# A change to a kernel

A Trainium2 kernel in raw Bass. Each change is traced through the code before it is run; then its result is given, and at the end why.

## The inputs

From the reference program:

~~~python
D_MODEL = 1024
BATCH = 1
SEQ = 512
DEPTH = 2
HEAD_DIM = 64
NSA_HEADS = 8
NSA_KV_GROUPS = 1
NSA_HPG = NSA_HEADS // NSA_KV_GROUPS
SB_HEADS = 4
SB_HEAD_DIM = 128
ROPE_THETA = 500000.0
ROT_DIM = HEAD_DIM // 4
CMP_BLOCK = 32
CMP_STRIDE = 16
CMP_HIDDEN = 256
SEL_BLOCK = 64
SEL_TOP_N = 8
WINDOW = 512
Q_BLOCK = 128
D_FF = 4 * D_MODEL
RMS_EPS = 1e-6
NSA_W = NSA_HEADS * HEAD_DIM
KV_W = NSA_KV_GROUPS * HEAD_DIM
SB_W = SB_HEADS * SB_HEAD_DIM
IN_W = NSA_W + 6 * KV_W + 3 * NSA_HEADS + 3 * SB_W + 2 * D_MODEL
GRID_W = 64
CTX_LEN = 256
N_MIXERS = 2
D_FF_2 = 4 * D_MODEL
N_MOD = 6
NORM_EPS = 1e-6
MLA_HEADS = 8
MLA_NOPE = 128
MLA_ROPE = 64
MLA_V = 128
MLA_Q_RANK = 384
MLA_KV_RANK = 256
ROPE_BASE = 10000.0
GLA_HEADS = 4
GLA_DK = D_MODEL // 2 // GLA_HEADS
GLA_DV = D_MODEL // GLA_HEADS
GLA_GATE_RANK = 16
GLA_TAU = 16.0
GLA_CHUNK = 64
_drawn_inputs = setup_inputs
def setup_inputs(seed=0):
    out = dict(first_inputs(seed))
    for name, value in second_inputs(seed + 1).items():
        if name != "x":
            out[name + "_2"] = value
    return out
def setup_inputs(seed=0):
    import zlib
    import numpy as np
    out = dict(_drawn_inputs(seed))
    spreads = {}
    factors = {'ctx_2': 2.671,
     'norm_g_2': 5.792,
     'mla_g_q_2': 8.0,
     'mla_g_kv_2': 8.0,
     'gla_b_gate_2': 6.349,
     'gla_g_o_2': 8.0}
    for name, (base, spread) in spreads.items():
        noise = np.random.default_rng([zlib.crc32(name.encode()), seed]).standard_normal(out[name].shape)
        drawn = base * np.exp(spread * noise) if base else spread * noise
        out[name] = jnp.asarray(drawn.astype(out[name].dtype))
    for name, factor in factors.items():
        out[name] = (out[name] * factor).astype(out[name].dtype)
    return out
~~~

## The kernel

This version passes the check below. Parts that the changes do not touch are left out, as marked.

~~~python
from contextlib import ExitStack, contextmanager
import numpy as np
import concourse.bass as bass
from concourse import mybir
F32 = mybir.dt.float32
F32R = mybir.dt.float32r
I32 = mybir.dt.int32
U32 = mybir.dt.uint32
ALU = mybir.AluOpType
ACT = mybir.ActivationFunctionType
AX_X = mybir.AxisListType.X
P = 128
D = 1024
KT = D // P
# ... lines 15 to 32 left out
FF_GROUPS = 8
# ... lines 34 to 36 left out
U_ADA = 24
ADA_W = U_ADA * 256 // FF_GROUPS
ADA_C = ADA_W // P
# ... lines 40 to 103 left out
def split_lo(dve, k, n, width=UNIT, it=0, per=0):
    dve.wait_ge(k.w_hi, n + 1 + per * it)
    dve.tensor_tensor(k.wlo[:, slot(k, n), 0:width], k.raw[:, n % 2, 0:width],
                      k.whi[:, slot(k, n), 0:width].bitcast(F32), ALU.subtract).then_inc(k.w_lo, 1)
def unit_ready(pe, k, n, it=0, per=0):
# ... lines 109 to 114 left out
        last = pe.matmul(out, wlo, xhi, start=False, stop=stop)
# ... lines 116 to 127 left out
        last = mm3(pe, outs, whi, wlo, xs, i == 0, i == len(w_tiles) - 1)
# ... lines 129 to 138 left out
class Norm:
    NAMES = ("squared", "summed", "root", "column", "inverse", "spread", "gathered")
    def __init__(self, k, name, src, kt, tok, bank, it=0, sems=None, adds=None):
        self.k, self.src, self.kt, self.tok, self.bank, self.it = k, src, kt, tok, bank, it
# ... lines 143 to 146 left out
        self.squared, self.summed, self.root, self.column, self.inverse, self.spread, self.gathered = self.sems
        self.sums = self.rb = k.ps[:, bank * 512:bank * 512 + tok]
        self.stat, self.nst = k.ps[:, 3584:3584 + self.nt], k.nst
    def at(self, it):
        return Norm(self.k, self.name, self.src, self.kt, self.tok, self.bank, it, self.sems)
    def act_square(self, act, t):
        k, tok = self.k, self.tok
        if t >= 2:
            act.wait_ge(self.summed, t - 1 + self.kt * self.it)
# ... lines 156 to 159 left out
    def act_root(self, act):
        act.wait_ge(self.summed, self.adds * (self.it + 1))
        act.activation(self.k.root[:, 0:self.tok], self.sums[0:1, :], ACT.Sqrt,
                       bias=self.k.c["eps"][0:1, 0:1]).then_inc(self.root, 1)
    def act_root_columns(self, act):
        act.wait_ge(self.summed, self.adds * (self.it + 1))
        act.activation(self.k.root_cols[:, 0:self.nt], self.stat, ACT.Sqrt,
                       bias=self.k.c["eps"][:, 0:1]).then_inc(self.column, 1)
    def act_all(self, act, before=None):
# ... lines 169 to 175 left out
    def pe_add(self, pe, t):
# ... lines 177 to 181 left out
        last.then_inc(self.summed, 1)
# ... lines 183 to 198 left out
    def act_square_cols(self, act, i, t, c0, w):
        k = self.k
        if i >= 2:
            act.wait_ge(self.summed, i - 1)
        act.activation(k.sqt[:, i % 2, c0:c0 + w], self.src[:, t, c0:c0 + w], ACT.Square,
                       scale=float((self.kt * P) ** -0.5)).then_inc(self.squared, 1)
    def pe_add_cols(self, pe, i, t, c0, w):
        k = self.k
        pe.wait_ge(self.squared, i + 1)
        pe.matmul(self.sums[:, c0:c0 + w], k.c["ones"], k.sqt[:, i % 2, c0:c0 + w],
                  start=t == 0, stop=t == self.kt - 1).then_inc(self.summed, 1)
    def act_context_first(self, act, before=None):
# ... lines 211 to 229 left out
    def pe_column_sums(self, pe):
# ... lines 231 to 234 left out
        last.then_inc(self.summed, self.adds)
    def pe_all(self, pe, before=5):
# ... lines 237 to 266 left out
class Normed:
    def __init__(self, k, name, norm, hi, lo, parts):
        self.k, self.norm, self.hi, self.lo, self.parts = k, norm, hi, lo, parts
        self.scaled, self.hi_done, self.lo_done = [k.sem(f"{name}_{s}") for s in ("scaled", "hi_done", "lo_done")]
    def dve(self, dve):
# ... lines 272 to 274 left out
        def lo(t):
            dve.wait_ge(self.hi_done, np_ * (t + 1))
            for c0, w, scale, shift in self.parts:
                src = k.sqt[:, t % 2, c0:c0 + w]
                hi = self.hi[:, t, c0:c0 + w].bitcast(F32)
                dst = self.lo[:, t, c0:c0 + w]
                if shift is None:
                    dve.tensor_tensor(dst, src, hi, ALU.subtract).then_inc(self.lo_done, 1)
                else:
                    dve.scalar_tensor_tensor(dst, src, shift[:, t:t + 1], hi, ALU.add,
                                             ALU.subtract).then_inc(self.lo_done, 1)
        for t in range(kt):
            if t >= 2:
                dve.wait_ge(self.lo_done, np_ * (t - 1))
            for c0, w, scale, shift in self.parts:
                dve.scalar_tensor_tensor(k.sqt[:, t % 2, c0:c0 + w], n.src[:, t, c0:c0 + w],
                                         scale[:, t:t + 1], n.rb[:, c0:c0 + w], ALU.mult,
                                         ALU.mult).then_inc(self.scaled, 1)
# ... lines 293 to 295 left out
    def act(self, act):
        k, n = self.k, self.norm
        np_ = len(self.parts)
        for t in range(n.kt):
            act.wait_ge(self.scaled, np_ * (t + 1))
# ... lines 301 to 305 left out
class Residual:
    def __init__(self, k, name, norm, x, parts):
        self.k, self.norm, self.x, self.parts = k, norm, x, parts
        self.scaled, self.even, self.odd = [k.sem(f"{name}_{s}") for s in ("scaled", "even", "odd")]
    def add(self, e, t, sem):
        n = self.norm
        e.wait_ge(self.scaled, len(self.parts) * (t + 1))
        e.tensor_tensor(self.x[:, t, 0:n.tok], self.x[:, t, 0:n.tok], n.src[:, t, 0:n.tok], ALU.add).then_inc(sem, 1)
    def dve(self, dve):
        n = self.norm
        for t in range(n.kt):
            for c0, w, scale in self.parts:
                dve.scalar_tensor_tensor(n.src[:, t, c0:c0 + w], n.src[:, t, c0:c0 + w], scale[:, t:t + 1],
                                         n.rb[:, c0:c0 + w], ALU.mult, ALU.mult).then_inc(self.scaled, 1)
# ... lines 320 to 326 left out
class Seam:
# ... lines 328 to 428 left out
    def dve_scale(self, dve, p, t):
# ... lines 430 to 432 left out
        dve.scalar_tensor_tensor(self.y[:, t, c], self.y[:, t, c], self.parts[p][0][:, t:t + 1], self.rows_bank(p),
                                 ALU.mult, ALU.mult).then_inc(self.s["scaled"], 1)
    def add(self, e, p, t, sem):
        c = self.cols(p)
        e.wait_ge(self.s["scaled"], KT * p + t + 1)
# ... lines 438 to 451 left out
    def dve_h_lo(self, dve, p, t):
        c, shift = self.cols(p), self.parts[p][2]
        dve.wait_ge(self.s["h_hi"], KT * p + t + 1)
        src, hi, lo = self.buffer(t, c), self.k.hhi[:, t, c].bitcast(F32), self.k.hlo[:, t, c]
        if shift is None:
            dve.tensor_tensor(lo, src, hi, ALU.subtract).then_inc(self.s["h_lo"], 1)
        else:
            dve.scalar_tensor_tensor(lo, src, shift[:, t:t + 1], hi, ALU.add, ALU.subtract).then_inc(self.s["h_lo"], 1)
class ProjectHead:
# ... lines 461 to 519 left out
    def first_weights(self, u, i, m):
        k = self.k
        a = i * 256 + m * P
        hi, lo = self.early if u == 0 else (k.whi[:, slot(k, self.n0 + 5), :], k.wlo[:, slot(k, self.n0 + 5), :])
        return hi[:, a:a + P], lo[:, a:a + P]
    def act(self, act):
        k, n0, seam = self.k, self.n0, self.seam
        def take(p, j):
# ... lines 528 to 534 left out
            act.activation(dst, src, ACT.Copy).then_inc(self.taken, 1)
# ... lines 536 to 544 left out
        for j in range(4, KT):
            take(0, j)
            if j == 5:
                n = n0 + 4
                act.wait_ge(k.w_loaded[n % 2], 16 * (n // 2 + 1))
                act.activation(self.early[0], k.raw[:, n % 2, :], ACT.Copy).then_inc(k.w_hi, 1)
# ... lines 551 to 568 left out
    def dve(self, dve):
# ... lines 570 to 576 left out
        for j in range(4, KT):
            seam.dve_gather(dve, 0, j)
            if j == 5:
                n = n0 + 4
                dve.wait_ge(k.w_hi, n + 1)
                dve.tensor_tensor(self.early[1], k.raw[:, n % 2, :], self.early[0].bitcast(F32),
                                  ALU.subtract).then_inc(k.w_lo, 1)
# ... lines 584 to 795 left out
def stage_compress(nc, k, b):
# ... lines 797 to 803 left out
    with nc.Block() as block:
# ... lines 805 to 845 left out
        def _(act):
# ... lines 847 to 849 left out
            for br in range(2):
                act.activation(b.ks_hi[:, br, :], b.kr[:, br, :], ACT.Copy, scale=K_SCALE).then_inc(k_hi, 1)
            act.activation(b.vhi, b.v, ACT.Copy).then_inc(v_hi, 1)
            act.activation(b.identr, k.c["ident"], ACT.Copy)
            act.activation(b.causalr, k.c["causal"], ACT.Copy)
            gelu_row(0)
            for h in range(HEADS):
                own, _ = head_rows(h)
                act.activation(b.qs[own, h, :], b.qr[own, h // 2, :], ACT.Copy).then_inc(q_hi, 1)
            gelu_row(1)
            for c in range(2):
                act.wait_ge(turned, c + 1)
                src = k.ps[:, 1024 + 512 * c:1024 + 512 * c + 2 * NCP].rearrange("p (h c) -> p h c", c=NCP)
                act.activation(b.hid[:, c, :, 0:NC], src[:, :, 0:NC], ACT.Copy).then_inc(copied, 1)
            act.wait_ge(outs_ready, 1)
            act.activation(b.kc[:, 0:NC], k.ps[:, 2048:2048 + NC], ACT.Copy)
            act.wait_ge(outs_ready, 2)
            act.activation(b.vc[0:NC, :], k.ps[0:NC, 2560:2560 + 64], ACT.Copy)
def stage_cmp_attention(nc, k, b):
    scored, masked, expd, probs, flipped, chain = (
        k.sem(f"ca_{s}") for s in ("scored", "masked", "exp", "probs", "flipped", "chain"))
    with nc.Block() as block:
# ... lines 872 to 887 left out
        def _(dve):
# ... lines 889 to 895 left out
            def bias_max(half):
# ... lines 897 to 907 left out
                dve.tensor_tensor(s, s, top.unsqueeze(3).to_broadcast([P, 2, HEADS, NC]), ALU.subtract).then_inc(masked, 1)
# ... lines 909 to 926 left out
        def _(act):
            def copy(t):
                act.wait_ge(flipped, t + 1)
                for g in range(2):
                    a = t * 512 + 2048 * g
                    act.activation(b.pct[0:NC, 4 * g:4 * g + 4, t * P:(t + 1) * P],
                                   k.ps[0:NC, a:a + 512].rearrange("p (h q) -> p h q", q=P), ACT.Copy)
# ... lines 934 to 939 left out
def stage_causal_attention(nc, k, b):
    names = ("scored", "maxed", "expd", "inverted", "scaled", "flipped", "pt_hi", "pt_lo", "summed", "hi_done", "lo_done")
# ... lines 942 to 955 left out
    with nc.Block() as block:
        @block.tensor
        def _(pe):
# ... lines 959 to 968 left out
            def flips(i):
                u, h, br, t = at_step(i)
                pe.wait_ge(s["scaled"], i + 1)
# ... lines 972 to 977 left out
            def values(u, part):
                h, br, j = u // 2, u % 2, QT - 1 - part
                bank = VALUES + (h % 2) * 512
                if br == 0 and part == 0:
# ... lines 982 to 984 left out
                if part == 0:
                    pe.wait_ge(s["pt_lo"], QT * (u + 1))
                out = k.ps[0:64, bank + j * P:bank + 512]
                hi, lo = b.pt[u % 2]
                vhi, vlo = b.vhi[:, j, 64 * br:64 * br + 64], b.vlo[:, j, 64 * br:64 * br + 64]
                pe.matmul(out, vhi, hi[:, j, j * P:SEQ], start=False, stop=True, skip_group_check=True)
                pe.matmul(out, vlo, hi[:, j, j * P:SEQ], start=False, stop=True, skip_group_check=True)
                last = pe.matmul(out, vhi, lo[:, j, j * P:SEQ], start=False, stop=True,
                                 skip_group_check=True)
                if j == 0:
                    last.then_inc(s["summed"], 1)
# ... lines 996 to 1006 left out
        def _(dve):
# ... lines 1008 to 1015 left out
            def low(i):
                u, h, br, t = at_step(i)
                w = (t + 1) * P
                hi, lo = (x[:, 0:t + 1, t * P:w] for x in b.pt[u % 2])
                dve.wait_ge(s["pt_hi"], i + 1)
                dve.tensor_tensor(lo, flip_tile(i, w).rearrange("p (j q) -> p j q", q=P), hi.bitcast(F32),
                                  ALU.subtract).then_inc(s["pt_lo"], 1)
            def head_low(h):
                bank, rows = VALUES + (h % 2) * 512, slice(64 * (h % 2), 64 * (h % 2) + 64)
                dve.wait_ge(s["hi_done"], h + 1)
                dve.tensor_tensor(b.onlo[rows, h // 2, :], k.ps[0:64, bank:bank + 512], b.onhi[rows, h // 2, :].bitcast(F32),
                                  ALU.subtract).then_inc(s["lo_done"], 1)
# ... lines 1028 to 1041 left out
        def _(pool):
            for i in range(STEPS):
# ... lines 1044 to 1046 left out
                pool.tensor_scalar(p, p, stat(i, 2), b.gate[:, t, 3 * h + 1 + br:3 * h + 2 + br], ALU.mult,
                                   ALU.mult).then_inc(s["scaled"], 1)
        @block.scalar
        def _(act):
# ... lines 1051 to 1058 left out
            def high(i):
# ... lines 1060 to 1062 left out
                if u >= 2:
                    act.wait_ge(s["summed"], u - 1)
                act.activation(b.pt[u % 2][0][:, 0:t + 1, t * P:w], flip_tile(i, w).rearrange("p (j q) -> p j q", q=P),
                               ACT.Copy).then_inc(s["pt_hi"], 1)
            def head_high(h):
                bank, rows = VALUES + (h % 2) * 512, slice(64 * (h % 2), 64 * (h % 2) + 64)
                act.wait_ge(s["summed"], 2 * h + 2)
                act.activation(b.onhi[rows, h // 2, :], k.ps[0:64, bank:bank + 512], ACT.Copy).then_inc(s["hi_done"], 1)
# ... lines 1071 to 1079 left out
def stage_stick_breaking(nc, k, b, stream, n0):
    names = ("zeroed", "staged", "scored", "absd", "expd", "logd", "soft", "totals", "weighed", "weights", "values", "summed", "hi_done",
# ... lines 1082 to 1085 left out
    with nc.Block() as block:
# ... lines 1087 to 1111 left out
        def head(pe, it, last_head):
# ... lines 1113 to 1130 left out
            last.then_inc(s["summed"], 1)
# ... lines 1132 to 1146 left out
        def _(dve):
            for it in range(SBH):
# ... lines 1149 to 1154 left out
                if it == 0:
# ... lines 1156 to 1158 left out
                    dve.tensor_tensor(b.early_lo, k.raw[:, n0 % 2, :], b.early_hi.bitcast(F32),
                                      ALU.subtract).then_inc(k.w_lo, 1)
                dve.wait_ge(s["summed"], it + 1)
                dve.tensor_copy(b.oshi[:, it, :], k.ps[:, 2048:2560]).then_inc(s["hi_done"], 1)
                dve.wait_ge(s["hi_done"], it + 1)
                dve.tensor_tensor(b.oslo[:, it, :], k.ps[:, 2048:2560], b.oshi[:, it, :].bitcast(F32),
                                  ALU.subtract).then_inc(s["lo_done"], 1)
        def stage_keys(act, H):
            act.activation(b.kst, b.sbk[:, H, :], ACT.Copy).then_inc(s["staged"], 1)
        def head_a(act, it, last_head):
# ... lines 1169 to 1183 left out
            act.wait_ge(s["summed"], it)
# ... lines 1185 to 1194 left out
def stage_merge(nc, k, b, stream, n0):
    names = ("ready", "taken_a", "taken_v", "gates", "part", "mixed", "hi_done", "lo_done")
# ... lines 1197 to 1199 left out
    with nc.Block() as block:
# ... lines 1201 to 1205 left out
        def _(pe):
            keep_busy(pe, k, 13)
            for it in range(TURNS):
                for pr in range(PAIRS):
                    for u in range(0 if it or pr else 1, 3):
                        n = n0 + 3 * pr + u
                        unit_ready(pe, k, n, it, per)
                        for g in range(2 if u == 2 else 1):
                            for m in range(2):
# ... lines 1215 to 1227 left out
                                elif g == 0:
# ... lines 1229 to 1236 left out
        def _(act):
            split_hi(act, k, n0 + 1)
            def turn(it, last_turn):
                for pr in range(PAIRS):
                    base = PAIRS * it + pr
                    for u in range(3):
# ... lines 1243 to 1253 left out
                        else:
                            for m in range(2):
                                act.wait_ge(s["mixed"], 2 * base + m + 1)
                                act.activation(b.mhi[:, 4 * it + 2 * pr + m, :], b.mt[:, m, :],
                                               ACT.Copy).then_inc(s["hi_done"], 1)
# ... lines 1259 to 1264 left out
        def _(dve):
            split_lo(dve, k, n0 + 1)
            def turn(it, last_turn):
                for pr in range(PAIRS):
                    base = PAIRS * it + pr
                    for u in range(3):
                        if u == 2:
# ... lines 1272 to 1276 left out
                            for m in range(2):
                                dve.wait_ge(s["ready"], 8 * base + 5 + m)
                                dve.wait_ge(s["taken_v"], 4 * base + 2)
                                dve.tensor_tensor(b.mt[:, m, :], k.ps[:, (6 + m) * 512:(7 + m) * 512], b.gt[:, 2 + m, :],
                                                  ALU.mult).then_inc(s["part"], 1)
                            for m in range(2):
                                dve.wait_ge(s["part"], 2 * base + m + 1)
                                dve.tensor_tensor(b.mt[:, m, :], b.mt[:, m, :], b.gt[:, m, :],
                                                  ALU.add).then_inc(s["mixed"], 1)
                            for m in range(2):
                                dve.wait_ge(s["hi_done"], 2 * base + m + 1)
                                i = 4 * it + 2 * pr + m
                                dve.tensor_tensor(b.mlo[:, i, :], b.mt[:, m, :], b.mhi[:, i, :].bitcast(F32),
                                                  ALU.subtract).then_inc(s["lo_done"], 1)
# ... lines 1291 to 1294 left out
            for it in range(TURNS):
                turn(it, it == TURNS - 1)
    return n0 + UNITS_MERGE
def stage_mlp(nc, k, name, stream, n0, y, hid_hi, hid_lo, tok, post, pre, last_unit, y_norm, head=None,
              ada=None):
    names = ("ready", "relu", "squared", "hid_hi", "hid_lo", "added")
# ... lines 1301 to 1307 stand in the diff
        res = Residual(k, f"{name}_r", n_post, k.x, post)
        n_pre = Norm(k, f"{name}_q", k.x, KT, tok, 5)
        normed = Normed(k, f"{name}_h", n_pre, k.hhi, k.hlo, pre)
    ring = 4
    T1, T2 = 4, KT
    last_u = n0 + UNITS_FF
    squares = (k.acc, k.diag)
    with nc.Block() as block:
        @block.sync
        def _(sp):
            def load_rows(it, j):
                sp.dma_start(ada.raw[j], ada.src(KT * it + j)).then_inc(loaded[j], 16)
# ... lines 1320 to 1323 left out
            if ada:
# ... lines 1325 to 1329 left out
            with sp.Fori(0, FF_GROUPS - 1) as it:
                for u in range(4, 6):
                    load_unit(sp, k, n0 + u, stream(n0 + u + 4 * it), it=it, per=4)
                if ada:
                    for j in range(KT):
                        sp.wait_ge(m["latent"], KT * it + j + 1)
                        sp.wait_ge(m["scaled"], KT * it + j + 1)
# ... lines 1337 to 1342 left out
        def _(pool):
# ... lines 1344 to 1347 left out
            if ada:
                with pool.Fori(0, FF_GROUPS) as it:
                    for j in range(1, KT):
                        pool.wait_ge(m["scaled"], KT * it + j + 1)
                        if j >= 2:
                            pool.wait_ge(m["context"], (KT - 1) * it + j - 1)
                        pool.tensor_tensor(ada.context, ada.context, ada.scaled[:, j % 2, :], ALU.add).then_inc(m["context"], 1)
        @block.tensor
        def _(pe):
            if head is None:
                n_post.pe_all(pe)
                n_pre.pe_all(pe, 9)
                unit_ready(pe, k, n0)
                first_tiles(pe, k, n0, 256, 2, tok, lambda i: normed.pe_wait(pe, i), s["ready"])
            else:
                head.pe(pe, s["ready"])
# ... lines 1364 to 1375 stand in the diff
                for j in range((2 if head is None else T1) if first else 0, T1 + T2):
                    u = j // 2 if j < T1 else 2 + (j - T1) // 4
                    n = n0 + u
                    if j in (0, 2, 4, 8):
                        unit_ready(pe, k, n, it, 4)
                    if j < T1:
                        if not first:
                            pe.wait_ge(s["added"], T2 * it - (T1 - 1 - j))
                    elif j < 2 * T1:
                        pe.wait_ge(s["relu"], T1 * it + (j - T1) + 1)
                    else:
                        pe.wait_ge(s["added"], T2 * it + j - 2 * T1 + 1)
                    _, outs = tile_out(k, j % ring, tok)
                    if j < T1:
                        last = dense_tile(pe, k, outs, unit_tiles(k, n, 0, KT, 256, j % 2), k.hhi, k.hlo, tok)
                    elif j == T1:
                        dense_tile(pe, k, outs, unit_tiles(k, n, 0, 4, 512, 0), hid_hi, hid_lo, tok,
                                   lambda i: pe.wait_ge(s["hid_lo"], T1 * it + i + 1), range(3))
                        first_outs = outs
                        continue
                    elif j == T1 + 1:
                        dense_tile(pe, k, outs, unit_tiles(k, n, 0, 4, 512, 1), hid_hi, hid_lo, tok, None, range(3))
                        pe.wait_ge(s["hid_lo"], T1 * it + T1)
# ... lines 1399 to 1401 left out
                    elif ada and j == T1 + T2 - 1:
# ... lines 1403 to 1406 left out
                    else:
                        last = dense_tile(pe, k, outs, unit_tiles(k, n, 0, 4, 512, (j - T1) % 4), hid_hi, hid_lo, tok)
                    last.then_inc(s["ready"], 1)
                if last_group:
                    if ada:
                        pe.wait_ge(m["out"], FF_GROUPS)
                    y_norm.pe_sum(pe)
            group(0, True)
            with pe.Fori(1, FF_GROUPS - 1) as it:
                group(it, False)
            group(FF_GROUPS - 1, False, True)
        @block.scalar
        def _(act):
# ... lines 1420 to 1426 left out
            def scale_rows(it, j):
                act.wait_ge(loaded[j], 16 * (it + 1))
                if j >= 3:
                    act.wait_ge(m["context"], (KT - 1) * it + j - 2)
                dst = ada.scaled[:, j % 2, :] if j else ada.context
                act.activation(dst, ada.raw[j], ACT.Copy, scale=k.cv[:, j, 1:2]).then_inc(m["scaled"], 1)
            def group(it, last_group):
                def hidden_hi(j):
                    act.wait_ge(s["relu"], T1 * it + j + 1)
                    act.activation(hid_hi[:, j, 0:tok], k.sqt[:, j % 2, 0:tok], ACT.Square).then_inc(s["hid_hi"], 1)
                for j in range(T1):
                    act.wait_ge(s["ready"], (T1 + T2) * it + j + 1)
                    base, _ = tile_out(k, j % ring, tok)
                    if j >= 2:
                        act.wait_ge(s["hid_lo"], T1 * it + j - 1)
                    act.activation(k.sqt[:, j % 2, 0:tok], k.ps[:, base:base + tok], ACT.Relu).then_inc(s["relu"], 1)
                    hidden_hi(j)
                    if j % 2:
                        split_hi(act, k, n0 + j // 2 + 2, (s["ready"], (T1 + T2) * it + j + 1), it=it, per=4)
                    if ada and j < 3:
                        scale_rows(it, j)
                if ada:
                    for j in range(3, KT):
# ... lines 1450 to 1468 stand in the diff
                y_norm.act_square_behind(act, t)
        @block.vector
        def _(dve):
            if head is None:
                n_post.dve_all(dve)
# ... lines 1474 to 1479 left out
            def latent_rows(it, j):
                dve.wait_ge(loaded[j], 16 * (it + 1))
                if j:
                    dve.wait_ge(m["latent"], KT * it + j)
                    dve.scalar_tensor_tensor(ada.latent, ada.raw[j], k.cv[:, j, 0:1], ada.latent, ALU.mult,
                                             ALU.add).then_inc(m["latent"], 1)
# ... lines 1486 to 1491 stand in the diff
                    relu, sq = k.sqt[:, j % 2, 0:tok], squares[j % 2][:, 0:tok]
                    dve.tensor_tensor(sq, relu, relu, ALU.mult).then_inc(s["squared"], 1)
                    dve.wait_ge(s["squared"], T1 * it + j + 1)
                    dve.wait_ge(s["hid_hi"], T1 * it + j + 1)
                    dve.tensor_tensor(hid_lo[:, j, 0:tok], sq, hid_hi[:, j, 0:tok].bitcast(F32),
                                      ALU.subtract).then_inc(s["hid_lo"], 1)
                    if j % 2:
                        split_lo(dve, k, n0 + j // 2 + 2, it=it, per=4)
                    if ada:
                        latent_rows(it, j)
                for j in range(T2):
                    dve.wait_ge(s["ready"], (T1 + T2) * it + T1 + j + 1)
                    base, _ = tile_out(k, (T1 + j) % ring, tok)
                    src = k.ps[:, base:base + tok]
                    if first:
                        dve.tensor_copy(y[:, j, 0:tok], src).then_inc(s["added"], 1)
                    else:
# ... lines 1509 to 1514 stand in the diff
                        y_norm.dve_gather(dve, j - 1)
                if last_group:
                    y_norm.dve_gather(dve, T2 - 1)
            group(0, True, False)
            with dve.Fori(1, FF_GROUPS - 1) as it:
                group(it, False, False)
            group(FF_GROUPS - 1, False, True)
    k.turned_from = NEVER
    return last_u
def stage_residual(nc, k, name, y, tok, post, norm, next_norm=None, next_unit=None, prefetch=None, reset=None, units=(), store=None):
    res = Residual(k, f"{name}_r", norm, k.x, post)
    with nc.Block() as block:
# ... lines 1527 to 1539 left out
        def _(pe):
# ... lines 1541 to 1543 left out
            elif next_norm is not None:
                next_norm.pe_all(pe)
        @block.scalar
        def _(act):
# ... lines 1548 to 1552 left out
            elif next_norm is not None:
# ... lines 1554 to 1571 left out
def stage_rope_tables(nc, k, b, positions, inv_freq, inputs, norm, stream):
# ... lines 1573 to 1578 left out
    with nc.Block() as block:
# ... lines 1580 to 1623 left out
        def _(act):
            act.wait_ge(x_loaded, 32)
            for t in range(KT):
                if t == 2:
                    act.wait_ge(sined, 1)
                    act.activation(b.sin, b.sin, ACT.Sin)
                    act.activation(b.cos, b.cos, ACT.Sin)
                norm.act_square_behind(act, t)
# ... lines 1632 to 1637 stand in the diff
U_GLA = 4
UNITS_2 = U_DOWN + 1 + MH + 4 + UNITS_FF + U_GATE + U_GLA * GH + UNITS_FF
MLA_SCALE = float(192 ** -0.5)
def modulation(dve, k, b):
    biased, scales = k.sem("mod_biased"), k.sem("mod_scales")
    dve.tensor_tensor(b.mod, b.mod, b.ada_b.unsqueeze(3).to_broadcast([P, ADA_TURNS, KT, 2]),
# ... lines 1644 to 1651 left out
def parts_of(b, layer, norm, tok, shift=None):
    out = []
    for v, (c0, w) in enumerate(((0, SEQ), (SEQ, CTX))):
        if c0 < tok:
            part = (c0, w, b.sc[:, 4 * layer + norm, :, v])
            out.append(part if shift is None else part + (b.mod[:, 6 * layer + shift, :, v],))
    return out
def stage_norm_dense(nc, k, name, stream, n0, n_units, width, cols, out, tok, parts, norm, split=0, after=2, before=None, beyond=0):
# ... lines 1660 to 1662 left out
    with nc.Block() as block:
# ... lines 1664 to 1691 left out
        def _(act):
            normed.act(act)
            for j in range(n_units * per):
                act.wait_ge(ready, j + 1)
                base, _ = tile_out(k, j % ring, tok)
                act.activation(out[:, j, 0:tok], k.ps[:, base:base + tok], ACT.Copy).then_inc(taken, 1)
# ... lines 1698 to 1700 left out
def mla_weights_hi(act, k, b, n):
    act.wait_ge(k.w_loaded[n % 2], 16 * (n // 2 + 1))
    act.activation(b.mwhi, b.mraw, ACT.Copy).then_inc(k.w_hi, 1)
def mla_weights_lo(dve, k, b, n):
    dve.wait_ge(k.w_hi, n + 1)
    dve.tensor_tensor(b.mwlo, b.mraw, b.mwhi.bitcast(F32), ALU.subtract).then_inc(k.w_lo, 1)
def stage_values(nc, k, b, down, stream, n0):
# ... lines 1708 to 1718 left out
    with nc.Block() as block:
# ... lines 1720 to 1762 left out
        def _(act):
            def values(first, last):
                for j in range(first, last):
                    t, g = outs[j]
                    act.wait_ge(ready, j + 1)
                    act.activation(heads_of(k.hhi, t, g), psum_tile(j).rearrange("p (h d) -> p h d", d=P), ACT.Copy,
# ... lines 1769 to 1772 left out
            for i in range(2):
                act.activation(b.raw_hi[:, i, :], ckv[:, i, :], ACT.Copy, scale=b.g_kv[:, i:i + 1]).then_inc(raw_hi, 1)
# ... lines 1775 to 1786 left out
            for rows in (low, high):
                act.activation(b.kr_hi[rows, :], by_cos, ACT.Copy, scale=MLA_SCALE).then_inc(rounded, 1)
# ... lines 1789 to 1793 left out
        def _(dve):
            def values(first, last):
                for j in range(first, last):
                    t, g = outs[j]
                    dve.wait_ge(hi_done, j + 1)
                    dve.scalar_tensor_tensor(heads_of(k.hlo, t, g), psum_tile(j).rearrange("p (h d) -> p h d", d=P),
                                             kv.nst[:, t:t + 1], heads_of(k.hhi, t, g).bitcast(F32), ALU.mult,
                                             ALU.subtract).then_inc(taken, 1)
            kv.dve_gather(dve, 1)
            for i in range(2):
                dve.wait_ge(raw_hi, i + 1)
                dve.scalar_tensor_tensor(b.raw_lo[:, i, :], ckv[:, i, :], b.g_kv[:, i:i + 1], b.raw_hi[:, i, :].bitcast(F32),
                                         ALU.mult, ALU.subtract).then_inc(raw_lo, 1)
# ... lines 1807 to 1812 left out
            dve.wait_ge(q.summed, 3)
# ... lines 1814 to 1816 left out
            for rows in (low, high):
                dve.scalar_tensor_tensor(b.kr_lo[rows, :], by_cos, MLA_SCALE, b.kr_hi[low, :].bitcast(F32),
                                         ALU.mult, ALU.subtract)
# ... lines 1820 to 1826 left out
def stage_latent_attention(nc, k, b, stream, n0):
    names = ("projected", "scored", "maxed", "expd", "inverted", "scaled", "flipped", "pt_hi", "pt_lo", "summed", "hi_done",
             "lo_done", "taken_hi", "taken_lo", "rope_cos", "rope_added", "rope_hi", "rope_lo")
    s = {n: k.sem(f"la_{n}") for n in names}
    U = TOK // P
# ... lines 1832 to 1873 left out
    def turned(i):
        _, w = keys(i % U)
        cols = slice((i % 2) * P, (i % 2) * P + P)
        hi, lo = b.pt[(i // 2) % 2]
        return (k.ps[:, FLIPS:FLIPS + w].rearrange("p (j q) -> p j q", q=P), hi[:, 0:w // P, cols], lo[:, 0:w // P, cols])
    with nc.Block() as block:
# ... lines 1880 to 1890 left out
        def _(pe):
# ... lines 1892 to 1916 left out
            def flips(i):
                pe.wait_ge(s["scaled"], i + 1)
# ... lines 1919 to 1924 left out
            def values(h, pair):
                k0, w = keys(2 * pair)
                hi, lo = b.pt[(U // 2 * h + pair) % 2]
# ... lines 1928 to 1932 left out
                for j in range(n):
                    t = k0 // P + j
                    vhi, vlo = k.hhi[:, h, t * P:(t + 1) * P], k.hlo[:, h, t * P:(t + 1) * P]
                    pe.matmul(out, vhi, hi[:, j, :], start=j == 0, stop=False)
                    pe.matmul(out, vhi, lo[:, j, :], start=False, stop=False)
                    last = pe.matmul(out, vlo, hi[:, j, :], start=False, stop=j == n - 1)
                last.then_inc(s["summed"], 1)
# ... lines 1940 to 1957 left out
        def _(dve):
# ... lines 1959 to 1963 left out
            def take(h, what):
                qn_hi, qn_lo, kn_hi, kn_lo, qr = b.sets[h % 2]
                src = slot_tile((h, what), 0, TOK)
                if what == "qn":
                    dve.wait_ge(s["taken_hi"], 2 * h + 1)
                    dve.tensor_tensor(qn_lo, src, qn_hi.bitcast(F32), ALU.subtract).then_inc(s["taken_lo"], 1)
                elif what == "kn":
                    dve.wait_ge(s["taken_hi"], 2 * h + 2)
                    dve.scalar_tensor_tensor(kn_lo, src, MLA_SCALE, kn_hi.bitcast(F32), ALU.mult,
                                             ALU.subtract).then_inc(s["taken_lo"], 1)
# ... lines 1974 to 1982 left out
            def rope_low(h):
                qr = b.sets[h % 2][4]
                dve.wait_ge(s["rope_hi"], h + 1)
                dve.tensor_tensor(qr[HIGH, :], b.by_cos, qr[LOW, :].bitcast(F32), ALU.subtract).then_inc(s["rope_lo"], 1)
# ... lines 1987 to 1989 left out
            def low(i):
                src, hi, lo = turned(i)
                dve.wait_ge(s["pt_hi"], i + 1)
                dve.tensor_tensor(lo, src, hi.bitcast(F32), ALU.subtract).then_inc(s["pt_lo"], 1)
            def out_low(h):
                dve.wait_ge(s["hi_done"], h + 1)
                dve.tensor_tensor(k.hlo[:, h, :], k.ps[:, VALUES:VALUES + TOK], k.hhi[:, h, :].bitcast(F32),
                                  ALU.subtract).then_inc(s["lo_done"], 1)
# ... lines 1998 to 2025 left out
        def _(pool):
            for i in range(STEPS):
                p = probs(i)
                pool.wait_ge(s["inverted"], i + 1)
                pool.tensor_scalar(p, p, stat(i, 2), k.c["ones"][:, 0:1], ALU.mult, ALU.mult).then_inc(s["scaled"], 1)
        @block.scalar
        def _(act):
# ... lines 2033 to 2035 left out
            def take(h, what):
                qn_hi, qn_lo, kn_hi, kn_lo, qr = b.sets[h % 2]
                src = slot_tile((h, what), 0, TOK)
                if what == "qn":
                    act.wait_ge(s["projected"], 3 * h + 2)
                    act.activation(qn_hi, src, ACT.Copy).then_inc(s["taken_hi"], 1)
                elif what == "kn":
                    act.wait_ge(s["projected"], 3 * h + 3)
                    act.activation(kn_hi, src, ACT.Copy, scale=MLA_SCALE).then_inc(s["taken_hi"], 1)
            def rope_high(h):
                qr = b.sets[h % 2][4]
                act.wait_ge(s["rope_added"], h + 1)
                act.activation(qr[LOW, :], b.by_cos, ACT.Copy).then_inc(s["rope_hi"], 1)
# ... lines 2049 to 2055 left out
            def high(i):
                src, hi, lo = turned(i)
                act.wait_ge(s["flipped"], i + 1)
                if i % 2 == 0 and i >= 4:
                    act.wait_ge(s["summed"], i // 2 - 1)
                act.activation(hi, src, ACT.Copy).then_inc(s["pt_hi"], 1)
            def out_high(h):
                act.wait_ge(s["summed"], 3 * h + 3)
                act.activation(k.hhi[:, h, :], k.ps[:, VALUES:VALUES + TOK], ACT.Copy).then_inc(s["hi_done"], 1)
# ... lines 2065 to 2088 left out
def stage_gla(nc, k, b, a, stream, n0, normed):
# ... lines 2090 to 2107 left out
    QK0, V, R, NEXT = n0 + 1, n0 + 2, n0 + 3, n0 + 4
# ... lines 2109 to 2116 left out
    with nc.Block() as block:
# ... lines 2118 to 2137 left out
        def turn_p(pe, it, last_turn):
# ... lines 2139 to 2208 left out
            last.then_inc(s["summed"], 1)
# ... lines 2210 to 2282 left out
        def turn_v(dve, it, last_turn):
# ... lines 2284 to 2292 left out
            for d in range(2):
                dve.wait_ge(s["logd"], 2 * it + d + 1)
                link(dve.scalar_tensor_tensor(g[d], g[d], 0.0, tail[d], ALU.min, ALU.subtract))
                link(dve.tensor_tensor_scan(cum[d], b.reset, g[d], 0.0, ALU.mult, ALU.add))
                total = chunked(cum[d])[:, :, CH - 1:CH]
                if d == 0:
                    dve.tensor_tensor(chunked(tail[0]), total.to_broadcast([P, NCH, CH]), chunked(cum[0]),
                                      ALU.subtract).then_inc(s["ends"], 1)
                    split_lo(dve, k, R, it=it, per=4)
                else:
                    link(dve.tensor_tensor(tail[1], cum[1], g[1], ALU.subtract))
                    dve.tensor_tensor(chunked(b.kt[:, 1, :]), total[:, 0:LAT].to_broadcast([P, LAT, CH]),
                                      chunked(tail[1][:, 0:SEQ]), ALU.subtract).then_inc(s["ends"], 1)
# ... lines 2306 to 2346 left out
            for t in range(2):
                dve.wait_ge(s["hi_done"], 2 * it + t + 1)
                dve.tensor_tensor(b.o_lo[:, t, :], b.of[:, t, :], b.o_hi[:, t, :].bitcast(F32),
                                  ALU.subtract).then_inc(s["lo_done"], 1)
# ... lines 2351 to 2369 left out
        def v_pair(act, pair, P0):
            a = V_AT[2 * pair]
            act.wait_ge(s["projected"], P0 + 3 + pair)
            act.activation(b.v[:, 2 * pair:2 * pair + 2, :].rearrange("p a b -> p (a b)"), k.ps[:, a:a + 512],
                           ACT.Copy).then_inc(s["taken_v"], 1)
        def take_q(act, head):
            act.wait_ge(s["projected"], TILES * head + 1)
            act.activation(b.q, Q_OUT[0], ACT.Copy, scale=float(P ** -0.5)).then_inc(s["taken_q"], 1)
        def take_k(act, head):
            act.wait_ge(s["projected"], TILES * head + 2)
            act.activation(b.k, k.ps[:, 1024:1024 + TOK], ACT.Copy).then_inc(s["taken_k"], 1)
        def turn_a(act, it, last_turn):
# ... lines 2382 to 2412 left out
            for d in range(2):
                act.wait_ge(s["flipped"], 2 * it + d + 1)
                act.activation(b.ket[:, d, :, :].rearrange("p a b -> p (a b)"), k.ps[:, PS_T[d]:PS_T[d] + TOK],
                               ACT.Copy).then_inc(s["turned"], 1)
            if not last_turn:
                split_hi(act, k, OUT, (s["projected"], P0 + 7), it=it, per=4)
            act.wait_ge(s["summed"], it + 1)
# ... lines 2420 to 2422 left out
            for t in range(2):
                act.activation(b.of[:, t, :], k.ps[:, PS_O[t]:PS_O[t] + 512], ACT.Copy).then_inc(s["o_out"], 1)
# ... lines 2425 to 2429 left out
            for t in range(2):
                act.wait_ge(s["value"], 2 * it + t + 1)
                act.activation(b.o_hi[:, t, :], b.of[:, t, :], ACT.Copy).then_inc(s["hi_done"], 1)
# ... lines 2433 to 2439 left out
        def _(act):
            normed.act(act)
            act.wait_ge(s["low_out"], 1)
            for c0, w, at in LOW_AT:
                act.activation(b.lr[:, c0:c0 + w], k.ps[:, at:at + w], ACT.Copy).then_inc(s["low"], 1)
# ... lines 2445 to 2451 left out
def second_block(nc, k, a, b):
    at = k.at
# ... lines 2454 to 2470 left out
    b.pt = [[at(f"mla_pt_{part}{i}", [P, TOK // P, 256], F32R, 183 + 12 * i + 6 * j) for j, part in enumerate(("hi", "lo"))]
# ... lines 2472 to 2507 left out
def second_arrays(g, a):
# ... lines 2509 to 2514 left out
    a["ada_w"] = np.stack([g["ada_w_2"][l].reshape(KT, P, FF_GROUPS, ADA_W).transpose(2, 0, 1, 3).reshape(FF_GROUPS * KT, P, ADA_W)
# ... lines 2516 to 2554 left out
def first_block(nc, k, a):
    at = k.at
# ... lines 2557 to 2598 left out
    b.ff_hi, b.ff_lo = at("ff_first_hi", [P, UNIT], F32R, 177), at("ff_first_lo", [P, UNIT], F32R, 185)
    b.gt, b.mt = at("gt", [P, 4, SEQ], F32, 161), at("mt", [P, 2, SEQ], F32, 169)
    ada = Bag()
    ada.raw = []
    for kb in (145, 191):
        raw = at(f"ada_raw{kb}", [P, KT // 2, ADA_W], F32, kb)
# ... lines 2605 to 2610 stand in the diff
        stream = lambda n: a["stream"][layer * UNITS_1 + n]
        ada.layer, ada.src = layer, lambda n: a["ada_w"][layer, n]
        b.w2_src = [a["cmp_w2"][layer, c] for c in range(2)]
        b.cw_src = [a["cmp_w1"][layer, u] for u in range(UNITS_CMP)]
        b.pe_src = [a["cmp_pe"][layer, c] for c in range(2)]
        rings(k, "qkv", 175)
# ... lines 2617 to 2626 left out
        n = stage_mlp(nc, k, "ff", stream, n + 4, y, hid_hi, hid_lo, SEQ, None, None, UNITS_1, ff_norm, wo, ada)
# ... lines 2628 to 2647 left out
    at = k.at
# ... lines 2649 to 2651 left out
def build(nc, a):
    with ExitStack() as es:
# ... lines 2654 to 2681 left out
        k.ps = es.enter_context(nc.psum_tensor("ps", [P, 4096], F32))[:]
        origin = -(-nc.sbuf_base // 32) * 32
        def at(name, shape, dt, kb):
            return nc.alloc_sbuf_tensor_at(name, shape, dt, offset=origin + int(kb * 1024))[:]
        k.at, k.rings, k.turned_from = at, {}, NEVER
        k.consts = consts = at("consts", [P, len(CONSTS) * P], F32, 0)
        k.c = {n: consts[:, i * P:(i + 1) * P] for i, n in enumerate(CONSTS)}
        k.c["eps"] = k.c["small"][:, 0:1]
        k.x = at("x", [P, KT, TOK], F32, 7)
        k.raw = at("w_raw", [P, 2, UNIT], F32, 31)
        k.sqt, k.acc, k.diag = at("sq", [P, 2, TOK], F32, 47), at("acc", [P, TOK], F32, 53), at("diag", [P, TOK], F32, 56)
# ... lines 2693 to 2698 stand in the diff
def feature_major(t):
    n, d = t.shape
    return np.ascontiguousarray(t.T.reshape(d // P, P, n).transpose(1, 0, 2))
def units(w, kt, cols, n):
    w = np.concatenate([w, np.zeros((w.shape[0], n * cols - w.shape[1]), w.dtype)], 1) if w.shape[1] < n * cols else w
    return w.reshape(kt, P, n, cols).transpose(2, 1, 0, 3).reshape(n, P, kt * cols)
def mlp_units(w1, w2):
    out = []
    for g in range(FF_GROUPS):
# ... lines 2708 to 2751 left out
~~~

## The check

Each version is built for the chip and then run in the instruction-level simulator with its race detector on. The run must end, and the outputs must be finite and agree with the reference within bounds. A version can fail by a data race, a semaphore race, a deadlock, NaN or inf, wrong values, a read of memory that it has not written, or a refusal by the build. The simulator fills memory that was never written with NaN and refuses most reads of bytes that still belong to an earlier tile.

## Change 1, to the kernel above

~~~diff
--- before.py
+++ after.py
@@ -1301,7 +1301,7 @@
     s = {n: k.sem(f"{name}_{n}") for n in names}
     if ada:
         loaded = [k.sem(f"{name}_ada_loaded{i}") for i in range(KT)]
-        names = ("latent", "scaled", "context", "summed", "out")
+        names = ("latent", "scaled", "context", "hi", "lo", "summed", "out")
         m = {n: k.sem(f"{name}_ada_{n}") for n in names}
     if head is None:
         n_post = Norm(k, f"{name}_p", y, KT, tok, 1)
@@ -1364,12 +1364,11 @@
             def sum_rows(it, quarter):
                 if quarter == 0:
                     pe.wait_ge(m["out"], it)
-                    pe.wait_ge(m["latent"], KT * (it + 1))
-                    pe.wait_ge(m["context"], (KT - 1) * (it + 1))
+                    pe.wait_ge(m["lo"], 2 * (it + 1))
                 for c, v in [(c, v) for c in range(ADA_C) for v in range(2)][3 * quarter:3 * quarter + 3]:
-                    part = (ada.latent, ada.context)[v]
-                    last = pe.matmul(k.ps[:, 3584 + 2 * c + v:3585 + 2 * c + v], part[:, c * P:(c + 1) * P],
-                                     k.c["ones"][:, 0:1], start=True, stop=True)
+                    out = k.ps[:, 3584 + 4 * c + 2 * v:3586 + 4 * c + 2 * v]
+                    pe.matmul(out, ada.hi[:, v, c * P:(c + 1) * P], ada.ones, start=True, stop=False)
+                    last = pe.matmul(out, ada.lo[:, v, c * P:(c + 1) * P], ada.ones, start=False, stop=True)
                 if quarter == 3:
                     last.then_inc(m["summed"], 1)
             def group(it, first, last_group=False):
@@ -1450,19 +1449,29 @@
                         scale_rows(it, j)
                 if not last_group:
                     split_hi(act, k, n0 + 4, (s["ready"], (T1 + T2) * it + 8), it=it, per=4)
+                if ada and not last_group:
+                    sums_hi(it)
                 if not last_group:
                     split_hi(act, k, n0 + 5, (s["ready"], (T1 + T2) * it + 12), it=it, per=4)
                 if ada and not last_group:
                     take_rows(it)
+            def sums_hi(it):
+                act.wait_ge(m["context"], (KT - 1) * (it + 1))
+                act.wait_ge(m["latent"], KT * (it + 1))
+                act.activation(ada.hi[:, 0, :], ada.latent, ACT.Copy).then_inc(m["hi"], 1)
+                act.activation(ada.hi[:, 1, :], ada.context, ACT.Copy).then_inc(m["hi"], 1)
             def take_rows(it):
                 act.wait_ge(m["summed"], it + 1)
                 act.activation(k.mod[:, bass.ds((FF_GROUPS * ada.layer + it) * 2 * ADA_C, 2 * ADA_C)],
-                               k.ps[:, 3584:3584 + 2 * ADA_C], ACT.Copy).then_inc(m["out"], 1)
+                               k.ps[:, 3584:3584 + 4 * ADA_C].rearrange("p (c z) -> p c z", z=2)[:, :, 0],
+                               ACT.Copy).then_inc(m["out"], 1)
             with act.Fori(0, FF_GROUPS - 1) as it:
                 group(it, False)
             group(FF_GROUPS - 1, True)
             y_norm.act_table(act)
             for t in range(KT):
+                if ada and t == T1:
+                    sums_hi(FF_GROUPS - 1)
                 if ada and t == KT - 1:
                     take_rows(FF_GROUPS - 1)
                 act.wait_ge(s["added"], T2 * (FF_GROUPS - 1) + t + 1)
@@ -1486,6 +1495,10 @@
                 else:
                     dve.wait_ge(m["summed"], it)
                     dve.tensor_scalar(ada.latent, ada.raw[0], k.cv[:, 0, 0:1], None, ALU.mult).then_inc(m["latent"], 1)
+            def sums_lo(it, v):
+                part = (ada.latent, ada.context)[v]
+                dve.wait_ge(m["hi"], 2 * it + v + 1)
+                dve.tensor_tensor(ada.lo[:, v, :], part, ada.hi[:, v, :].bitcast(F32), ALU.subtract).then_inc(m["lo"], 1)
             def group(it, first, last_group):
                 for j in range(T1):
                     dve.wait_ge(s["relu"], T1 * it + j + 1)
@@ -1509,6 +1522,8 @@
                         dve.tensor_tensor(y[:, j, 0:tok], src, y[:, j, 0:tok], ALU.add).then_inc(s["added"], 1)
                     if ada and j < KT - T1:
                         latent_rows(it, T1 + j)
+                    elif ada and j in (5, 6):
+                        sums_lo(it, j - 5)
                     if j % 4 == 3 and not last_group:
                         split_lo(dve, k, n0 + 4 + j // 4, it=it, per=4)
                     if last_group and j:
@@ -1632,6 +1647,7 @@
             act.wait_ge(inputs_loaded, 16 * len(inputs[2:]))
             norm.act_table(act)
             norm.act_root_columns(act)
+            act.activation(k.ones, k.c["ones"][:, 0:2], ACT.Copy)
             act.activation(k.cv, k.cv, ACT.Silu).then_inc(silu, 1)
             act.wait_ge(silu, 1)
 U_DOWN, U_GATE = 3, 1
@@ -2605,6 +2621,8 @@
         ada.raw = [*ada.raw, *(raw[:, i, :] for i in range(KT // 2))]
     ada.latent, ada.context = at("ada_latent", [P, ADA_W], F32, 177), at("ada_context", [P, ADA_W], F32, 180)
     ada.scaled = at("ada_scaled", [P, 2, ADA_W], F32, 183)
+    ada.hi, ada.lo = at("ada_sum_hi", [P, 2, ADA_W], F32R, 183), at("ada_sum_lo", [P, 2, ADA_W], F32R, 177)
+    ada.ones = k.ones
     y = at("y1", [P, KT, SEQ], F32, 161)
     hid_hi, hid_lo = at("hid_hi1", [P, 4, SEQ], F32R, 129), at("hid_lo1", [P, 4, SEQ], F32R, 137)
     with nc.Fori(0, DEPTH) as layer, k.sem_scope():
@@ -2693,6 +2711,7 @@
         k.nst, k.root = at("norm_stat", [P, 8], F32, 59), k.acc[0:1, :]
         k.root_cols = at("norm_roots", [P, 8], F32, 59.0625)
         k.tiny = at("tiny", [P, 1], F32, 207.75)
+        k.ones = at("ones_r", [P, 2], F32R, 207.78125)
         k.cv, k.mod = at("cvec", [P, KT, 2], F32, 59.25), at("mod", [P, ADA_TURNS * KT * 2], F32, 207)
         second = first_block(nc, k, a)
         second_block(nc, k, a, second)
~~~

### Trace

1. Hunks in order.
 - Names: semaphores `hi` and `lo` join `m`.
 - PE `sum_rows`: waits on `latent` and `context` become `lo`; single matmuls become hi and lo pairs into two columns each, 24 columns from 3584.
 - ACT: `sums_hi` is added in each group but the last and at `t == T1` of the tail; `take_rows` reads every second column.
 - DVE: `sums_lo` is added, called at j = 5 and 6.
 - Rope stage: ACT writes `k.ones`.
 - First block: `ada.hi` at 183, `ada.lo` at 177, `ada.ones`.
 - Build: `k.ones`, 8 bytes at 207.78125.

2. Addresses. `ADA_W = 24 * 256 // 8 = 768`, so one row set is 3072 bytes, 3 KiB. `ada.latent` is 177 to 180, `ada.context` 180 to 183, `ada.scaled` 183 to 189. `ada.lo[:, 0]` lies exactly on latent, `ada.lo[:, 1]` exactly on context, and `ada.hi` exactly on the two `scaled` halves. `y1` ends at 161 + 16 = 177 and the second `raw` starts at 191. No byte outside the old ada ranges is touched, but every access now has an alias to order.

3. Does `sums_hi` overwrite `scaled` while Pool still reads it? It waits `m["context"]` for `(KT - 1) * (it + 1)`, which is 7, 14, and 56 for it = 7. Pool increments seven times per turn, and its j = 7 add is the last reader. ACT's own earlier `scaled` writes were consumed by Pool through `m["scaled"]`, so the same wait orders them too. It also waits latent 8, 16, 64, the last DVE write of latent. Both source rows are complete before ACT reads them.

4. Does `sums_lo` overwrite its inputs too early? For v = 0 it waits hi = 2·it + 1, raised on completion of ACT's read of latent. For v = 1 it waits 2·it + 2, after ACT read context. ACT had waited Pool's final context increment and DVE's final latent increment, so both rows reach DVE ordered through `hi`, including DVE's read of its own latent. The subtract reads and writes the same addresses element for element, two-source fp32 without an offset. The Trainium skill (VectorE page) gives `tensor_tensor` no two-port mode, so one half does not run ahead of the other.

5. Reuse in the next turn. PE reads hi and lo, and quarter 3 increments `summed`. ACT's `take_rows(it)` waits `summed` it + 1 before turn it + 1 writes context (j = 0) and `scaled` (j = 1 and up). DVE's first latent write has `dve.wait_ge(m["summed"], it)`, so turn 1 waits for 1. Pool's writes follow ACT's `scaled` increments. PE increments the semaphore on its last matmul, and the TensorE page states that matmuls start and complete in program order, so the earlier quarters are covered. The reuse is ordered.

6. Could a cycle form? Middle turn it = 3, with ready base 36. ACT does `split_hi(n0 + 4)` at ready 44, then `sums_hi`, and only then waits ready 48 for `n0 + 5`. Latent 32 comes from DVE j = 3, after ready 44 and before its `split_lo`. DVE j = 5 needs ready 46 and hi 7; j = 6 needs ready 47 and hi 8. The exact `sum_rows` calls, about lines 1399 to 1406, are left out; the printed branch `elif ada and j == T1 + T2 - 1` places special work on the tile giving ready 48. At that tile PE has already issued 47, so lo 8 can arrive. The wait `m["out"]` of 3 was met by the previous `take_rows`. Turn 0 has the same offsets, with hi 1 and 2, lo 2.

7. Last turn, it = 7: ACT skips both in-group calls. In the tail it does t = 0 to 3, needing added up to 60, then `sums_hi(7)` before waiting 61. DVE at j = 5 calls `sums_lo(7, 0)` before `dve_gather(4)`; by then it has gathered rows 0 to 3, enough for ACT's squares to t = 3 with two buffers, though the body of `act_square_behind` is left out. PE's last tile needs added 8·7 + 4 = 60 and lo 16. `take_rows` at t = 7 needs summed 8 and stands before the wait for added 64, which DVE raises only after ready 96. PE can reach both. `y_norm.pe_sum` still waits out 8. No cycle shows.

8. Semaphores. `hi` is raised only by ACT, two per turn; `lo` only by DVE, two per turn; `summed` still once per turn. Thresholds 2·it + 1, 2·it + 2 and 2·(it + 1) match. Each semaphore has a single in-order producer, so different increments cannot meet one wait.

9. PSUM. c runs 0 to 5, so the last output is 3584 + 20 + 2 = 3606 to 3608, in bank 7, which holds 3584 to 4095. Each pair is start then stop, adjacent. The PSUM page says a start clears written bits for the bank but keeps data; finished pairs need no further addition, so their values stand. `take_rows` picks column 4c + 2v, position 2c + v, the old order. Its destination is `2 * ADA_C` = 12 columns and its view has 12 elements. It reads after `summed`, and the next turn's matmuls wait `out`, so ACT and PE do not meet in the bank there.

10. Operands. Stationary [128, 128] F32R, moving `ada.ones` [128, 2] F32R, output [128, 2] fp32. hi is written by an ACT copy into F32R, lo by a DVE subtract into F32R, the same hi and lo split used for weights. Values: hi + lo times 1 recovers the row sum, since 1 is exact.

11. `k.ones`: who writes it first? ACT in `stage_rope_tables`, from `k.c["ones"][:, 0:2]`. The same queue has already read `k.c["eps"]`, part of the same `consts` tile, in `act_root_columns`, and its waits before that include `inputs_loaded` for all of `inputs[2:]`. The copy carries no increment, but its readers are in a later Block, and ACT has further semaphored work behind it. The call order is left out; it supplies the `cv` and rope tables that the layers use, so it must precede them.

12. Space. mod at 207 has 192 columns by the `take_rows` index, 768 bytes, ending at 207.75. tiny is 4 bytes at 212736; ones occupies 212768 to 212776. 208 KiB is 212992, leaving 216 bytes less the origin, which is not printed. tiny already stood 32 bytes lower. A refusal would need the origin to fall in a narrow window.

13. Closure order: `sums_hi` is defined after `group` but before the `act.Fori` that calls it, so the name resolves.

14. Weighing: no fault follows from the printed lines. The riskiest access is `ada.lo` written over latent and context, closed by `dve.wait_ge(m["hi"], 2 * it + v + 1)` together with ACT's two waits in `sums_hi`. The residual doubt is the unprinted placement of `sum_rows` and the origin. The forecast is that the version passes.

Verdict before the run: it passes the check (chance of passing: 84 in 100).

### Result

The version passed the check. It also gave the right result on a Trainium2 chip.

## Why change 1 passed

A near version failed with a data race:

~~~text
RaceCondition: Single-core race (core 0)
WRITE(ada_sum_hi_295) without proper synchronization with prior op READ(ada_scaled_294) which is Pool instruction #103, but this WRITE is only synchronized with Pool instructions through #102.
Prior Instruction I-4955 :  PL TensorTensor wait:S[ff_ada_context]>=R[Pool_tmp_4952] out=[dt.float32@ada_context_293_set:[[768, 128], [1, 768]]] in=[dt.float32@ada_context_293_set:[[768, 128], [1, 768]], dt.float32@ada_scaled_294_set:[[1536, 128], [1, 768]]] op=AluOpType.add  update:S[ff_ada_context]++1
[cut]
~~~

From that version to this one:

~~~diff
--- before.py
+++ after.py
@@ -1450,5 +1450,5 @@
                 if not last_group:
                     split_hi(act, k, n0 + 4, (s["ready"], (T1 + T2) * it + 8), it=it, per=4)
-                if ada:
+                if ada and not last_group:
                     sums_hi(it)
                 if not last_group:
@@ -1457,7 +1457,7 @@
                     take_rows(it)
             def sums_hi(it):
+                act.wait_ge(m["context"], (KT - 1) * (it + 1))
                 act.wait_ge(m["latent"], KT * (it + 1))
                 act.activation(ada.hi[:, 0, :], ada.latent, ACT.Copy).then_inc(m["hi"], 1)
-                act.wait_ge(m["context"], (KT - 1) * (it + 1))
                 act.activation(ada.hi[:, 1, :], ada.context, ACT.Copy).then_inc(m["hi"], 1)
             def take_rows(it):
@@ -1471,4 +1471,6 @@
             y_norm.act_table(act)
             for t in range(KT):
+                if ada and t == T1:
+                    sums_hi(FF_GROUPS - 1)
                 if ada and t == KT - 1:
                     take_rows(FF_GROUPS - 1)
~~~

The easiest place to break is the first copy in `sums_hi`. `ada.hi` starts at 183, exactly where `ada.scaled` lies, so `ada.hi[:, 0, :]` overwrites the half that Pool reads at j = 2, 4 and 6. The copy's source, `ada.latent`, comes from DVE, and waiting for it says nothing about Pool.

The line that keeps it right is `act.wait_ge(m["context"], (KT - 1) * (it + 1))`, placed before both copies. Pool raises `context` seven times a turn, each add after j = 1 first waiting for its predecessor, so the full count shows that every read of both halves has ended.

The near version put that wait between the copies. Before the first copy, ACT's strongest wait on Pool was then the one in `scale_rows` for j = 7, `(KT - 1) * it + j - 2`, which is 7·it + 5 and covers the adds through j = 5 only. The j = 6 add, which reads half 0, was left open. The message says this: the WRITE of `ada_sum_hi` is ordered through Pool #102, while the READ of `ada_scaled` is #103. That #103 is a j = 6 add is likely, since the message prints no j.

The deciding rule comes from code and message: a write over aliased bytes must be ordered after the old bytes' last reader (here by a wait), whatever its source needs.

The trace in hindsight. The forecast was right. Step 3 decided it: it asked whether `sums_hi` overwrites `scaled` under Pool and closed the question with the `context` count of 7, 14 and 56. Step 14 ranked `ada.lo` over latent and context as the riskiest access, while the near run broke on `ada.hi` over `scaled`; of the waits it cites, ACT's `context` wait is the one that covers that too.

Steps 6 and 7 rested on the unprinted calls of `sum_rows` and the body of `act_square_behind`, step 11 on an unprinted call order, and step 12 on an unprinted origin. The pass settles that no deadlock arises and that `k.ones` fits and is written in time; the right result on the chip agrees.

To carry over. When a new buffer is laid over an old one, check for each half that the writer is ordered after the old half's last reader, before the first write and not only before the second.
